# A change to a kernel

A Trainium2 kernel in Tile. Each change is traced through the code before it is run; then its result is given, and at the end why.

## The inputs

From the reference program:

~~~python
D_MODEL = 1024
BATCH = 1
SEQ = 512
DEPTH = 2
CHUNK = 64
Q_BLOCK = 128
N_A_LAYERS = DEPTH // 2
N_B_LAYERS = DEPTH - N_A_LAYERS
SSM_GROUP = 16
N_GROUPS = D_MODEL // SSM_GROUP
SSM_STATE = 64
HEAD_DIM = 64
N_HEADS = D_MODEL // HEAD_DIM
D_FF = 2816
CONV_W = 3
EPS = 1e-6
DT_MIN = 1e-3
DT_MAX = 1e-1
kernel_name = "yoco_s5_stickbreak_hybrid"
_drawn_inputs = setup_inputs
def setup_inputs(seed: int = 0) -> dict:
    key = jax.random.key(seed)
    ks = iter(jax.random.split(key, 32))
    def nrm(shape, scale):
        return scale * jax.random.normal(next(ks), shape, jnp.float32)
    def gain(shape):
        return 1.0 + nrm(shape, 0.02)
    d, f = D_MODEL, D_FF
    na, nb = N_A_LAYERS, N_B_LAYERS
    G, P, H = N_GROUPS, SSM_STATE, SSM_GROUP
    n_idx = jnp.arange(P, dtype=jnp.float32)
    x = nrm((BATCH, SEQ, d), 1.0)
    a_norm = gain((na, d))
    a_w_in = nrm((na, d, d), d ** -0.5)
    a_lam_re = -0.5 + nrm((na, G, P), 0.01)
    a_lam_im = math.pi * n_idx + nrm((na, G, P), 0.01)
    a_b_re = nrm((na, G, P, H), (2 * H) ** -0.5)
    a_b_im = nrm((na, G, P, H), (2 * H) ** -0.5)
    a_c_re = nrm((na, G, H, P), P ** -0.5)
    a_c_im = nrm((na, G, H, P), P ** -0.5)
    a_d = nrm((na, d), 1.0)
    a_log_dt = jax.random.uniform(next(ks), (na, G), jnp.float32, math.log(DT_MIN), math.log(DT_MAX))
    a_w_glu = nrm((na, d, 2 * d), d ** -0.5)
    kv_norm = gain((d,))
    w_kv = nrm((d, 2 * d), d ** -0.5)
    k_norm = gain((HEAD_DIM,))
    b_norm = gain((nb, d))
    b_w_q = nrm((nb, d, d), d ** -0.5)
    b_q_norm = gain((nb, HEAD_DIM))
    b_w_o = nrm((nb, d, d), d ** -0.5)
    ffn_norm = gain((DEPTH, d))
    ffn_w_up = nrm((DEPTH, d, 2 * f), d ** -0.5)
    ffn_conv_w = nrm((DEPTH, CONV_W, f), CONV_W ** -0.5)
    ffn_conv_b = nrm((DEPTH, f), 0.02)
    ffn_w_down = nrm((DEPTH, f, d), f ** -0.5)
    return {"x": x, "a_norm": a_norm, "a_w_in": a_w_in, "a_lam_re": a_lam_re, "a_lam_im": a_lam_im,
            "a_b_re": a_b_re, "a_b_im": a_b_im, "a_c_re": a_c_re, "a_c_im": a_c_im, "a_d": a_d,
            "a_log_dt": a_log_dt, "a_w_glu": a_w_glu, "kv_norm": kv_norm, "w_kv": w_kv, "k_norm": k_norm,
            "b_norm": b_norm, "b_w_q": b_w_q, "b_q_norm": b_q_norm, "b_w_o": b_w_o,
            "ffn_norm": ffn_norm, "ffn_w_up": ffn_w_up, "ffn_conv_w": ffn_conv_w,
            "ffn_conv_b": ffn_conv_b, "ffn_w_down": ffn_w_down}
def setup_inputs(seed=0):
    import zlib
    import numpy as np
    out = dict(_drawn_inputs(seed))
    spreads = {}
    factors = {'a_norm': 5.938,
     'a_lam_re': 8.0,
     'kv_norm': 5.124,
     'k_norm': 8.0,
     'b_norm': 8.0,
     'b_q_norm': 8.0,
     'ffn_norm': 2.875,
     'ffn_conv_b': 4.198}
    for name, (base, spread) in spreads.items():
        noise = np.random.default_rng([zlib.crc32(name.encode()), seed]).standard_normal(out[name].shape)
        drawn = base * np.exp(spread * noise) if base else spread * noise
        out[name] = __import__('jax').numpy.asarray(drawn.astype(out[name].dtype))
    for name, factor in factors.items():
        out[name] = (out[name] * factor).astype(out[name].dtype)
    return out
~~~

## The kernel

This version passes the check below. Parts that the changes do not touch are left out, as marked.

~~~python
import math
from contextlib import ExitStack
import concourse.bass as bass
import concourse.tile as tile
from concourse import mybir
from concourse.masks import make_identity
F32 = mybir.dt.float32
F32R = mybir.dt.float32r
BF16 = mybir.dt.bfloat16
AF = mybir.ActivationFunctionType
ALU = mybir.AluOpType
PSUM = bass.MemoryType.PSUM
P = 128
T = 512
D = 1024
DC = D // P
FF = 2816
FC = FF // P
NH = 16
HD = 64
EPS = 1e-6
LINE = 16
def lined(make, shape, dt, **kw):
    n = math.prod(shape[1:])
    if n % LINE == 0:
        return make(shape, dt, **kw)
    t = make([shape[0], -(-n // LINE) * LINE], dt, **kw)[:, :n]
    return t if len(shape) == 2 else t.rearrange("p (a b) -> p a b", b=shape[2])
SQ_DVE = (True, False, True)
class Env:
    def __init__(self, ctx, tc):
        self.tc = tc
        self.nc = tc.nc
        self.sb = ctx.enter_context(tc.tile_pool(name="sb", bufs=1))
        self.pp = ctx.enter_context(tc.tile_pool(name="pp", bufs=1, space=PSUM))
# ... lines 36 to 38 left out
        self.ident = self.tile([P, P], F32, "ident")
        make_identity(nc, self.ident)
        self.ones = self.tile([P, P], F32, "ones")
        nc.vector.memset(self.ones, 1.0)
        self.epst = self.tile([P, 1], F32, "epst")
        nc.vector.memset(self.epst, EPS)
        self.h = self.tile([P, DC, T], F32, "hT")
        self.hT = [self.h[:, i] for i in range(DC)]
    def tile(self, shape, dt, tag, bufs=1):
        self.n += 1
        return lined(self.sb.tile, shape, dt, name=f"t{self.n}_{tag}", tag=tag, bufs=bufs)
    def scope(self, name):
        return self.tc.tile_pool(name=name, bufs=1, reuse_waits="tile")
    def pt(self, pool, shape, dt, tag, bufs=1):
        self.n += 1
        return lined(pool.tile, shape, dt, name=f"p{self.n}_{tag}", tag=tag, bufs=bufs)
    def bank(self, i=None):
        if i is None:
            i = self.bi
            self.bi = (self.bi + 1) % 8
        self.n += 1
        return self.pp.tile([P, T], F32, name=f"b{self.n}_{i}", tag=f"b{i}", bufs=1)
class WStream:
    RAW, OUT = 3, 3
    def __init__(self, env, plan):
        self.e = env
        self.plan = plan
        self.raw = {}
        self.half = {}
        self.done = {}
        self.ld = 0
        self.sp = 0
        self.i = 0
        self.look = self.OUT - 1
    def _load(self, i):
        ap, nk, nc_, gain = self.plan[i][:4]
        t = self.e.tile([P, nk, nc_], F32, "wraw", self.RAW)
        self.e.nc.sync.dma_start(t, ap.rearrange("(k p) c -> p k c", p=P))
        self.raw[i] = t
    def ahead(self, n):
        while self.ld < n:
            self._load(self.ld)
            self.ld += 1
    def split(self, n):
        while self.sp < n:
            self.high(self.sp)
            self.low(self.sp)
    def high(self, i):
        e, nc = self.e, self.e.nc
        ap, nk, nc_, gain = self.plan[i][:4]
        t = self.raw.pop(i)
        hi = e.tile([P, nk, nc_], F32R, "whi", self.OUT)
        if gain is None:
            nc.scalar.copy(hi, t)
        else:
            for k in range(nk):
                nc.scalar.activation(hi[:, k], t[:, k], AF.Copy, scale=gain[:, k : k + 1])
        self.half[i] = t, hi
    def low(self, i):
        e, nc = self.e, self.e.nc
        ap, nk, nc_, gain = self.plan[i][:4]
        eng = nc.gpsimd if len(self.plan[i]) > 4 and self.plan[i][4] else nc.vector
        t, hi = self.half.pop(i)
        lo = e.tile([P, nk, nc_], F32R, "wlo", self.OUT)
        if gain is None:
# ... lines 104 to 111 left out
    def take(self):
        i = self.i
        self.i += 1
        n = len(self.plan)
        while self.ld < min(n, i + self.look + self.RAW - 1):
            if self.ld - self.sp >= self.RAW:
                self.split(self.sp + 1)
            self.ahead(self.ld + 1)
        self.split(min(n, i + self.look))
        return self.done.pop(i)
def split_x(e, srcs, gain, tag="x"):
    nc = e.nc
    hi = [e.tile([P, T], F32R, f"{tag}hi{i}") for i in range(len(srcs))]
    lo = [e.tile([P, T], F32R, f"{tag}lo{i}") for i in range(len(srcs))]
    for i, s in enumerate(srcs):
        split_one(e, s, hi[i], lo[i], None if gain is None else gain[:, i : i + 1])
    return hi, lo
def split_one(e, s, hi, lo, gain=None):
    nc = e.nc
    if gain is None:
        nc.scalar.copy(hi, s)
        nc.vector.tensor_tensor(out=lo, in0=s, in1=hi, op=ALU.subtract)
    else:
        nc.scalar.activation(hi, s, AF.Copy, scale=gain)
        nc.vector.scalar_tensor_tensor(out=lo, in0=s, scalar=gain, in1=hi, op0=ALU.mult, op1=ALU.subtract)
def exp_ln_tables(e):
    nc = e.nc
    e.tc.keep_in_program_order(nc.scalar.add_instruction(
        mybir.InstLoadActFuncSet(name=nc.get_next_instruction_name(), act_func_set_id=6, ins=[], outs=[])))
def rsqrt_act(e, out, ms, shape, tag):
    nc = e.nc
    y = e.tile(shape, F32, f"{tag}y")
    t = e.tile(shape, F32, f"{tag}t")
    nc.scalar.activation(y, ms, AF.Ln)
    nc.scalar.activation(y, y, AF.Exp, scale=-0.5)
    nc.vector.tensor_tensor(out=t, in0=y, in1=y, op=ALU.mult)
    nc.vector.scalar_tensor_tensor(out=t, in0=t, scalar=-0.5, in1=ms, op0=ALU.mult, op1=ALU.mult)
    nc.vector.scalar_tensor_tensor(out=out, in0=t, scalar=1.5, in1=y, op0=ALU.add, op1=ALU.mult)
def rsqrt(*args):
    for _ in rsqrt_steps(*args):
        pass
def rsqrt_steps(e, out, ms, shape, tag):
    v = e.nc.vector
    i = e.tile(shape, mybir.dt.int32, f"{tag}i")
    t = e.tile(shape, F32, f"{tag}t")
    yield v.tensor_scalar(
        out=i, in0=ms.bitcast(mybir.dt.int32), scalar1=-0.5, scalar2=1597463007.0, op0=ALU.mult, op1=ALU.add)
    y = i.bitcast(F32)
    for k in range(4):
        yield v.tensor_tensor(out=t, in0=y, in1=y, op=ALU.mult)
        yield v.scalar_tensor_tensor(out=t, in0=t, scalar=-0.5, in1=ms, op0=ALU.mult, op1=ALU.mult)
        o = out if k == 3 else y
        yield v.scalar_tensor_tensor(out=o, in0=t, scalar=1.5, in1=y, op0=ALU.add, op1=ALU.mult)
def sum_sq(e, pool, srcs, v=True):
    nc = e.nc
    acc = e.pt(pool, [P, T], F32, "ssacc")
    for i, s in enumerate(srcs):
        t = e.pt(pool, [P, T], F32, "sstmp", 2) if i else acc
        nc.scalar.activation(t, s, AF.Square)
        if i:
            (nc.vector if v else nc.gpsimd).tensor_tensor(out=acc, in0=acc, in1=t, op=ALU.add)
    return acc
def rstd_cols(e, acc, bank=None):
    nc = e.nc
    ps = e.bank(bank)
    for tb in range(4):
        nc.tensor.matmul(ps[:, tb : tb + 1], acc[:, tb * P : (tb + 1) * P], e.ones[:, 0:1], start=True, stop=True)
    ms = e.tile([P, 4], F32, "rsms")
    nc.vector.tensor_scalar(out=ms, in0=ps[:, 0:4], scalar1=1.0 / D, scalar2=EPS, op0=ALU.mult, op1=ALU.add)
    r = e.tile([P, 4], F32, "rstd4", 2)
    rsqrt(e, r, ms, [P, 4], "rs")
    return r
def rstd_rows(e, pool, r, bank=None):
    nc = e.nc
    dg = e.pt(pool, [P, 4, P], F32, "fv", 2)
    for tb in range(4):
        nc.vector.tensor_scalar(out=dg[:, tb], in0=e.ident, scalar1=r[:, tb : tb + 1], scalar2=None, op0=ALU.mult)
    ps = e.bank(bank)
    nc.tensor.matmul(ps, e.ones, dg.rearrange("p a b -> p (a b)"), start=True, stop=True)
    out = e.pt(pool, [P, T], F32, "rsrow")
    nc.scalar.copy(out, ps)
    return out
def mm3(nc, ps, whi, wlo, xhi, xlo, start, stop):
    nc.tensor.matmul(ps, whi, xhi, start=start, stop=False)
    nc.tensor.matmul(ps, whi, xlo, start=False, stop=False)
    nc.tensor.matmul(ps, wlo, xhi, start=False, stop=stop)
def fm_chunk(e, ws, ps, pieces, xhi, xlo):
    k = 0
    tot = sum(pieces)
    for nk in pieces:
        whi, wlo = ws.take()
        for j in range(nk):
            mm3(e.nc, ps, whi[:, j], wlo[:, j], xhi[k], xlo[k], k == 0, k == tot - 1)
            k += 1
# ... lines 206 to 221 left out
LAST_DOWN = ((2, 3, 6, 7), (4, 5, 0, 1))
TURN_H = (3, 6, 9, 12)
def turn_h(e, i):
    pss = [e.bank(6 + j) for j in range(2)]
    for j, ps in enumerate(pss):
        for tb in range(4):
            c = slice(tb * P, (tb + 1) * P)
            e.nc.tensor.transpose(ps[:, c], e.hT[2 * i + j][:, c], e.ident)
    for j, ps in enumerate(pss):
        e.nc.scalar.copy(e.hT[2 * i + j], ps)
def ffn(e, ws, gain, cw, cb, out=None):
    nc = e.nc
# ... lines 234 to 292 left out
def attn_plan(w_kv, w_q, gkv, gb):
    plan = []
    for g in range(4):
        for w, c0, gain in ((w_kv, 0, gkv), (w_q, 0, gb), (w_kv, D, gkv)):
            for k in (0, 4):
                plan.append((w[k * P : (k + 4) * P, c0 + g * 256 : c0 + (g + 1) * 256], 4, 256, gain[:, k : k + 4]))
    return plan
def wo_plan(w_o):
    plan = []
    for a, b in WO_PARTS[:-1]:
        n = D // (b - a)
        plan += [(w_o[a * P : b * P, c : c + n], b - a, n, None) for c in range(0, D, n)]
    return plan + [(w_o[i * P : (i + 1) * P], 1, D, None) for i in range(*WO_PARTS[-1])]
def attn_consts(e, pool):
    nc = e.nc
    c = {}
    c["identr"] = e.pt(pool, [P, P], F32R, "identr")
    nc.vector.tensor_copy(c["identr"], e.ident)
    c["edge"] = e.pt(pool, [P, T], F32, "edge")
    nc.gpsimd.memset(c["edge"], 0.0)
    nc.gpsimd.affine_select(
        out=c["edge"], in_=c["edge"], compare_op=ALU.not_equal, fill=1.0, base=T - P - 1, pattern=[[-1, T]],
        channel_multiplier=1)
    return c
MAIN_RATIO = 0.792
WO_RATIO = 0.743
TURNS = tuple((head, kind) for head in range(2) for kind in ("k", "q"))
PAIR = (
# ... lines 321 to 323 left out
LAST_BANKS = 6
DIRECT = 4
WO_PARTS = ((0, 4), (4, 6), (6, 8))
ZB = 3
WB = 7
SB = 1
RB = 2
KB = 1
class Attention:
# ... lines 333 to 351 left out
    def t(self, shape, dt, tag, bufs=1):
        self.e.n += 1
        return lined(self.pool.tile, shape, dt, name=f"a{self.e.n}_{tag}", tag=tag, bufs=bufs)
    def project(self, g):
        e, nc, ws = self.e, self.nc, self.ws
        for i, kind in enumerate(("k", "q", "v")):
# ... lines 358 to 377 left out
            else:
                raw = self.t([P, 16, HD], F32, "raw", RB)
                for b in range(2):
                    nc.scalar.copy(raw[:, 8 * b : 8 * b + 8].rearrange("p a b -> p (a b)"), pss[b])
                kh = self.t([P, 16, HD], F32, "kh", KB)
                nc.scalar.activation(kh, raw, AF.Square)
                ms = self.t([P, 4, 4], F32, "hms")
                flat = lambda t: t.rearrange("p a b -> p (a b)")
                nc.vector.tensor_reduce(out=flat(ms), in_=kh, axis=mybir.AxisListType.X, op=ALU.add)
                nc.vector.tensor_tensor(
                    out=ms, in0=ms, in1=self.r4sq.unsqueeze(2).broadcast_to([P, 4, 4]), op=ALU.mult)
                nc.vector.tensor_scalar(out=ms, in0=ms, scalar1=EPS, scalar2=None, op0=ALU.add)
                f = self.t([P, 4, 4], F32, "hf")
                rsqrt(e, flat(f), flat(ms), [P, 16], "hr")
                nc.vector.tensor_tensor(
                    out=f, in0=f, in1=self.r4.unsqueeze(2).broadcast_to([P, 4, 4]), op=ALU.mult)
                kh = self.t([P, 16, HD], F32, "kh", KB)
                nc.vector.tensor_tensor(
                    out=kh, in0=raw, in1=flat(f).unsqueeze(2).broadcast_to([P, 16, HD]), op=ALU.mult)
                if kind == "q":
                    nc.gpsimd.tensor_tensor(
                        out=kh, in0=kh, in1=self.grow.unsqueeze(1).broadcast_to([P, 16, HD]), op=ALU.mult)
                ks = self.t([P, 16, 2, HD], F32R, f"{kind}s", SB)
                nc.scalar.copy(ks[:, :, 0], kh)
                nc.vector.tensor_tensor(out=ks[:, :, 1], in0=kh, in1=ks[:, :, 0], op=ALU.subtract)
                self.st[g, kind] = ks
            yield
    def zbank(self):
        b = self.e.bank(2 + self.zb % ZB)
        self.zb += 1
        return b
    def tbank(self):
        b = self.e.bank((5, 7)[self.tb % 2])
        self.tb += 1
        return b
    def steps(self, pair):
# ... lines 414 to 417 left out
        def tr(hh, kind):
# ... lines 419 to 424 left out
            if kind == "q":
                q[hh] = self.t([P, T], F32R, "fmq", 4)
                nc.scalar.copy(q[hh], ps)
            else:
                a, b = (t[:, P:] for t in self.kpad[h])
                nc.vector.tensor_copy(a, ps)
                nc.scalar.copy(b[:HD], ps[HD:])
                nc.vector.tensor_copy(b[HD:], ps[:HD])
        def z(ps, o, hh, qb, start):
            lo = o - P if qb == 0 else o
            k0 = 0 if qb == 0 else P
            n = max((qb + 1) * P, 256)
            h = (2 * pair + hh) % 4
            for i, k in enumerate(self.kpad[h]):
                nc.tensor.matmul(
                    ps[:, lo : lo + n], q[hh][:, qb * P : (qb + 1) * P], k[:, k0 : k0 + n],
                    start=start and i == 0, stop=i == 1, skip_group_check=True)
# ... lines 442 to 464 left out
        def tstep(u):
# ... lines 466 to 475 left out
            for i in order:
                hh, qb, kb = blocks[i]
                v, o = place[hh, qb]
                o += kb * P
                m = nc.tensor.transpose(ps[:, i * P : (i + 1) * P], w[v][:, o : o + P], e.ident)
                if i != order[0]:
                    e.tc.keep_in_program_order(m)
            wt[u] = self.t([P, T], F32, "wt", 4)
            nc.scalar.copy(wt[u], ps)
        pv = []
        def pvmm(hh, kb, u, o, first=False, last=False, pin=True):
            if not pv:
                pv.append(e.bank(6))
            n = T - kb * P
            h = (2 * pair + hh) % 4
            m = nc.tensor.matmul(
                pv[0][hh * HD : (hh + 1) * HD, kb * P :], self.v[g][:, kb, h * HD : (h + 1) * HD], wt[u][:, o : o + n],
                start=first, stop=last, skip_group_check=True)
            if pin:
                e.tc.keep_in_program_order(m)
        def pstep(u):
# ... lines 497 to 504 left out
            else:
# ... lines 506 to 511 left out
                else:
                    hi, lo = (e.tile([P, T], F32R, f"x{n}{pair}") for n in ("hi", "lo"))
# ... lines 514 to 516 left out
    def schedule(self):
        S = {0: self.steps(0)}
# ... lines 519 to 534 left out
def wo_part(e, ws, o, pairs, last):
# ... lines 536 to 538 left out
    def add(d, ps):
        nc.vector.tensor_tensor(out=e.hT[d], in0=ps, in1=e.hT[d], op=ALU.add)
    if not last:
        for i in pairs:
# ... lines 543 to 545 left out
            hi[i] = e.tile([P, T], F32R, f"xhi{i}")
            lo[i] = e.tile([P, T], F32R, f"xlo{i}")
# ... lines 548 to 552 left out
                ps = e.bank(d % 2)
                col = slice((d - c) * P, (d - c + 1) * P)
                for j, i in enumerate(pairs):
                    mm3(nc, ps, whi[:, j, col], wlo[:, j, col], hi[i], lo[i], j == 0, j == len(pairs) - 1)
                    yield
                add(d, ps)
    else:
        w = {}
        for d0, d1 in ((0, LAST_BANKS), (LAST_BANKS, DC)):
            pss = [e.bank(d) for d in range(d0, d1)]
            for j, i in enumerate(pairs):
                if i not in w:
                    while i >= len(o):
                        yield
                    hi[i], lo[i] = o[i]
                    w[i] = ws.take()
                whi, wlo = w[i]
                for d, ps in zip(range(d0, d1), pss):
                    col = slice(d * P, (d + 1) * P)
                    mm3(nc, ps, whi[:, 0, col], wlo[:, 0, col], hi[i], lo[i], j == 0, j == len(pairs) - 1)
                    yield
                    if j == len(pairs) - 1:
                        add(d, ps)
def attention(e, ws, grow, r4=None):
    nc = e.nc
    with e.tc.tile_pool(name="attn", bufs=1, reuse_waits="tile") as pool:
        xhi, xlo = split_x(e, e.hT, None)
        if r4 is None:
            r4 = rstd_cols(e, sum_sq(e, pool, e.hT, False), 7)
        c = attn_consts(e, pool)
        a = Attention(e, pool, ws, c, grow, xhi, xlo, r4)
        for _ in a.project(0):
            pass
        side = a.schedule()
        n = main = 0
        for g in range(1, 4):
            for _ in a.project(g):
                main += 1
                while n < main * MAIN_RATIO:
                    next(side, None)
                    n += 1
        n = main = 0
        for lo, hi in WO_PARTS:
            last = hi == DC
            while len(a.o) < (lo + 1 if last else hi):
                next(side)
            for _ in wo_part(e, ws, a.o, range(lo, hi), last):
                main += 1
                while n < main * WO_RATIO:
                    next(side, None)
                    n += 1
G = 64
NP = 32
L = 8
C = T // L
TWO_PI = 2.0 * math.pi
INV_2PI = 1.0 / TWO_PI
MAGIC = 12582912.0
PI_A = 6.28125
PI_B = 0.0019350051879882812
PI_C = TWO_PI - PI_A - PI_B
PI_LIM = 3.1415925
GLU_PASSES = ((0, 4, 256), (4, 4, 256))
WIN_POOL = (1, 4)
ROT_POOL = 2
TAB_BUFS = 1
START_MANUAL = {mybir.EngineType.PE, mybir.EngineType.Activation, mybir.EngineType.DVE}
START = (
    "warm 4", "chain 20", "warm 6", "gains", "sq 0", "chain 1", "sq 1", "x 0", "sq 3", "high 0", "chain 9", "x 1",
    "x 2", "whi 0", "low 0", "high 1", "chain 2", "sq 2", "hT 1", "hT 0", "high 2", "x 3", "x 4", "wlo 0",
    "chain 5", "p 1", "chain 4", "low 1", "chain 1", "low 2", "chain 4", "high 3", "p 1", "x 5", "sq 7", "low 3",
    "p 3", "chain 7", "whi 1", "high 4", "high 5", "hT 2", "wlo 1", "low 4", "p 1", "hT 3", "x 6", "p 2", "x 7",
    "chain 10", "sq 5", "high 6", "sq 4", "sq 6", "high 7", "low 5", "hT 4", "bc", "p 1", "low 6", "st0", "whi 2",
    "chain 4", "p 3", "low 7", "hT 6", "hT 5", "st 1", "alt 3", "bc", "alt 3", "bc", "alt 1", "p 3",
    "alt 20", "wlo 2", "look 2", "p 1", "bc", "alt 1", "hT 7",
)
ST_BANK = 6
EXP_BANK = 7
G_BANK = 7
LAG_BANKS = ((1, 1), (6, 6), (6, 6), (6, 6))
P_BANKS = ((0, 1), (6, 0), (0, 1), (0, 1))
BC_BANKS = (4, 5, 4, 5)
X_BANKS = (2, 3, 4, 5, 6, 7, 2, 3)
GLU_POOL = (True, False)
ORDER = (
    10, "turn 0 0", 1, "weights 0 0", "weights 0 1", "rotations 0", 3, "vectors 0", "turn_weights 0 0", "lags 0 0",
    "turn_weights 0 1", 1, "turn_lags 0 0", "turn 0 1", "outs 0 1", "inject 0 0", "inject 0 1", "states 0", "lags 0 1",
    "weights 1 0", 1, "turn_lags 0 1", 3, "toeplitz 0 0", 1, "outs 0 0", 3, "toeplitz 0 1", 5, "turn 1 0", "turn 1 1",
    "output 0 0", "weights 1 1", 1, "outs 1 0", "output 0 1", "rotations 1", "turn_output 0 0", "outs 1 1",
    "turn_weights 1 0", 1, "turn_output 0 1", "turn_weights 1 1", "inject 1 0", "inject 1 1", "states 1", "lags 1 0",
    1, "vectors 1", "turn_lags 1 0", "lags 1 1", 2, "weights 2 0", "turn_lags 1 1", "toeplitz 1 0", "toeplitz 1 1", 9,
    "turn 2 0", "turn 2 1", "output 1 0", 2, "turn_weights 2 0", "output 1 1", "weights 2 1", "outs 2 0",
    "turn_output 1 0", "rotations 2", 1, "turn_output 1 1", "outs 2 1", "turn_weights 2 1", "inject 2 0", "inject 2 1",
    "states 2", "lags 2 0", 2, "vectors 2", "weights 3 0", "turn_lags 2 0", "lags 2 1", 2, "turn 3 0", "vectors 3",
    "turn_lags 2 1", "toeplitz 2 0", "toeplitz 2 1", "turn 3 1", 6, "weights 3 1", "output 2 0", 2, "turn_weights 3 0",
    "output 2 1", "outs 3 0", "rotations 3", 2, "turn_output 2 0", "turn_weights 3 1", "outs 3 1", "inject 3 0",
    "inject 3 1", "states 3", 2, "turn_output 2 1", "lags 3 0", 2, "turn_lags 3 0", "lags 3 1", 4, "turn_lags 3 1",
    "toeplitz 3 0", "toeplitz 3 1", 12, "output 3 0", 4, "turn_output 3 0", "output 3 1", 4, "turn_output 3 1",
)
def win_plan(w_in):
    return [(w_in[k * P : (k + 4) * P, q * 256 : (q + 1) * 256], 4, 256, None, (q, k) > WIN_POOL) for q in range(4) for k in (0, 4)]
def glu_plan(w_glu):
    return [
        (w_glu[k * P : (k + nk) * P, c0 + c : c0 + c + n], nk, n, None, GLU_POOL[i])
        for i, (k, nk, n) in enumerate(GLU_PASSES) for c in range(0, D, n) for c0 in (D, 0)]
def flat(t):
    n = len(t.shape) - 1
    names = "abcd"[:n]
    return t.rearrange(f"p {' '.join(names)} -> p ({' '.join(names)})")
def rev_angle(e, pool, r, ang, shape, tag):
    v = e.nc.vector
    n = e.pt(pool, shape, F32, f"{tag}n")
    yield v.tensor_scalar(out=n, in0=ang, scalar1=INV_2PI, scalar2=MAGIC, op0=ALU.mult, op1=ALU.add)
    yield v.tensor_scalar(out=n, in0=n, scalar1=-MAGIC, scalar2=None, op0=ALU.add)
    src = ang
    for c in (PI_A, PI_B, PI_C):
        yield v.scalar_tensor_tensor(out=r, in0=n, scalar=-c, in1=src, op0=ALU.mult, op1=ALU.add)
        src = r
    yield v.tensor_scalar(out=r, in0=r, scalar1=PI_LIM, scalar2=-PI_LIM, op0=ALU.min, op1=ALU.max)
def exact_exp(e, pool, out, x, shape, tag, bank=None):
    v = e.nc.vector
    if bank is None:
        c = e.pt(pool, shape, F32, f"{tag}c")
    else:
        c = e.bank(bank)[:, 0 : shape[1] * shape[2]].rearrange("p (a b) -> p a b", a=shape[1])
    n = e.pt(pool, shape, F32, f"{tag}n")
    r = e.pt(pool, shape, F32, f"{tag}r")
    i = e.pt(pool, shape, mybir.dt.int32, f"{tag}i")
    yield v.tensor_scalar(out=c, in0=x, scalar1=-87.0, scalar2=88.0, op0=ALU.max, op1=ALU.min)
    yield v.tensor_scalar(out=n, in0=c, scalar1=1.0 / math.log(2.0), scalar2=MAGIC, op0=ALU.mult, op1=ALU.add)
    yield v.tensor_scalar(out=n, in0=n, scalar1=-MAGIC, scalar2=None, op0=ALU.add)
    hi = 0.693145751953125
    yield v.scalar_tensor_tensor(out=r, in0=n, scalar=-hi, in1=c, op0=ALU.mult, op1=ALU.add)
    yield v.tensor_scalar(out=i, in0=n, scalar1=127.0, scalar2=8388608.0, op0=ALU.add, op1=ALU.mult)
    yield v.scalar_tensor_tensor(out=r, in0=n, scalar=hi - math.log(2.0), in1=r, op0=ALU.mult, op1=ALU.add)
    yield v.tensor_scalar(out=c, in0=r, scalar1=1.0 / 5040.0, scalar2=None, op0=ALU.mult)
    for k in (720.0, 120.0, 24.0, 6.0, 2.0, 1.0):
        yield v.scalar_tensor_tensor(out=c, in0=c, scalar=1.0 / k, in1=r, op0=ALU.add, op1=ALU.mult)
    yield v.scalar_tensor_tensor(out=out, in0=c, scalar=1.0, in1=i.bitcast(F32), op0=ALU.add, op1=ALU.mult)
def cmul_steps(eng, tmp, o_re, o_im, a, b):
    for o, x, y, op in ((o_re, 0, 1, ALU.subtract), (o_im, 1, 0, ALU.add)):
        t1, t2 = tmp()
        yield eng.tensor_tensor(out=t1, in0=a[0], in1=b[x], op=ALU.mult)
        yield eng.tensor_tensor(out=t2, in0=a[1], in1=b[y], op=ALU.mult)
        yield eng.tensor_tensor(out=o, in0=t1, in1=t2, op=op)
def cmul(*args):
    run(cmul_steps(*args))
def run(steps):
    for _ in steps:
        pass
def alternate(*chains):
    chains = list(chains)
    while chains:
        for c in list(chains):
            try:
                yield next(c)
            except StopIteration:
                chains.remove(c)
class S5:
    def __init__(self, e, pool, ws):
        self.e, self.nc, self.pool, self.ws = e, e.nc, pool, ws
        self.kt, self.w1, self.up, self.u, self.tab, self.pv, self.gl, self.part, self.ktt = ({} for _ in range(9))
        self.ghi, self.glo = [], []
    def t(self, shape, dt, tag, bufs=1):
        return self.e.pt(self.pool, shape, dt, tag, bufs)
    def load(self, tmp, a_norm, x, lam_re, lam_im, log_dt, b_re, b_im, c_re, c_im, a_d):
        e, nc = self.e, self.nc
        self.slab = e.pt(tmp, [P, 2048], F32, "slab")
        self.xt = [e.pt(tmp, [P, D], F32, f"xt{j}") for j in range(4)]
        nrow = self.nrow = e.pt(tmp, [2 * DC, P], F32, "nrow")
        rows = self.rows = e.pt(tmp, [P, P], F32, "rows")
        ldt = self.ldt = e.pt(tmp, [96, 2], F32, "ldt")
        dma = nc.sync.dma_start
        dma(ldt[64:96], log_dt.rearrange("(q a) -> q a", a=2))
        dma(rows[0:32], lam_re.rearrange("(q a) p -> q (a p)", a=2))
        dma(rows[32:64], lam_im.rearrange("(q a) p -> q (a p)", a=2))
        xv = x.rearrange("(m i) d -> i m d", i=4)
# ... lines 730 to 745 left out
    def consts(self, tmp):
        e, nc = self.e, self.nc
        self.eye = self.t([P, 16], F32, "eye")
        nc.vector.tensor_reduce(
            out=self.eye, in_=e.ident.rearrange("p (b h) -> p h b", h=16), axis=mybir.AxisListType.X, op=ALU.add)
        self.iota = self.t([P, 16], F32, "iota")
        ii = e.pt(tmp, [P, 16], mybir.dt.int32, "iotai")
# ... lines 753 to 755 left out
        self.swap = e.pt(tmp, [P, P], F32, "swap")
        nc.gpsimd.tensor_copy(self.swap.rearrange("p (k c) -> p k c", k=2), e.ident.rearrange("p (c k) -> p k c", k=2))
        self.hpi = self.t([P, 1], F32, "hpi")
        nc.gpsimd.memset(self.hpi, math.pi / 2)
# ... lines 760 to 763 left out
        for t in self.tz + self.cm[0] + self.cm[1]:
            nc.gpsimd.memset(t, 0.0)
        self.vl = [self.t([P, 8, P], F32, f"vl{k}") for k in range(2)]
        self.s = [[self.t([P, 8, C], F32, f"s{i}{g}") for g in range(2)] for i in range(2)]
        for t in self.s[0] + self.s[1]:
            nc.gpsimd.memset(t[:, :, 0:1], 0.0)
    def steps(self, t):
        return t.rearrange("p (i k c) -> p k i c", i=4, k=2)
    def gains(self):
        e, nc = self.e, self.nc
        ps = e.bank(6)
        nc.tensor.transpose(ps[:, 0 : 2 * DC], self.nrow, e.ident[0 : 2 * DC, 0 : 2 * DC])
        self.gain = self.t([P, 2 * DC], F32, "gain")
        nc.vector.tensor_copy(self.gain, ps[:, 0 : 2 * DC])
        self.skip = self.t([P, DC, 16], F32, "skip")
        K = [P, DC, 16]
        nc.gpsimd.tensor_tensor(
            out=self.skip, in0=self.eye.unsqueeze(1).broadcast_to(K), in1=self.gain[:, DC:].unsqueeze(2).broadcast_to(K),
            op=ALU.mult)
        self.xhi, self.xlo, self.xps = [], [], []
    def turn_x(self, d):
        ps = self.e.bank(X_BANKS[d])
        for j in range(4):
            self.nc.tensor.transpose(
                ps[:, j * P : (j + 1) * P].rearrange("p (k c) -> p c k", k=2), self.xt[j][:, d * P : (d + 1) * P],
                self.e.ident)
        self.xps.append(ps)
    def high(self, d):
        hi = self.e.tile([P, T], F32R, f"xhi{d}")
        self.nc.scalar.activation(hi, self.xps[d], AF.Copy, scale=self.gain[:, d : d + 1])
        self.xhi.append(hi)
    def low(self, d):
        lo = self.e.tile([P, T], F32R, f"xlo{d}")
        self.nc.vector.scalar_tensor_tensor(
            out=lo, in0=self.xps[d], scalar=self.gain[:, d : d + 1], in1=self.xhi[d], op0=ALU.mult, op1=ALU.subtract)
        self.xlo.append(lo)
    def residual(self, d):
        self.nc.scalar.copy(self.e.hT[d].rearrange("p (c j) -> p j c", j=L), self.steps(self.xps[d]))
    def squares(self, tmp, h, j):
        sq = self.e.pt(tmp, [P, 512], F32, "sq")
        self.nc.scalar.activation(
            sq, self.xt[j][:, 512 * h : 512 * h + 512], AF.Square, accum_out=self.ss[:, h, j : j + 1])
    def stats(self):
        e, nc = self.e, self.nc
        self.r4 = self.t([P, 4], F32, "r4")
        m = self.t([P, 4], F32, "ms")
        yield nc.vector.tensor_tensor(out=m, in0=self.ss[:, 0], in1=self.ss[:, 1], op=ALU.add)
        ps = e.bank(ST_BANK)
        nc.tensor.matmul(ps[:, 0:4], self.swap, m, start=True, stop=True)
        yield nc.vector.tensor_scalar(out=m, in0=ps[:, 0:4], scalar1=1.0 / D, scalar2=EPS, op0=ALU.mult, op1=ALU.add)
        yield from rsqrt_steps(e, self.r4, m, [P, 4], "rs")
    def params(self, tmp):
        e, nc = self.e, self.nc
        S = [P, NP]
# ... lines 818 to 823 left out
        ps = e.bank(7)
        nc.tensor.transpose(ps[:, 0:96], self.rows[0:96], e.ident[0:96, 0:96])
        lam = e.pt(tmp, [P, 3, NP], F32, "lam")
        yield nc.vector.tensor_copy(flat(lam), ps[:, 0:96])
        den = e.pt(tmp, S, F32, "den")
        sq = e.pt(tmp, N2, F32, "sqd")
# ... lines 830 to 874 left out
        def factor():
            t1, t2 = (e.pt(tmp, S, F32, n) for n in ("f1", "f2"))
            yield ts(out=am, in0=self.are_[:, 1], scalar1=-1.0, scalar2=None, op0=ALU.add)
            for o, x, y, op in ((fre, am, self.aim_[:, 1], ALU.add), (fim, self.aim_[:, 1], am, ALU.subtract)):
                yield tt(out=t1, in0=x, in1=lam[:, 0], op=ALU.mult)
                yield tt(out=t2, in0=y, in1=lam[:, 1], op=ALU.mult)
                yield tt(out=o, in0=t1, in1=t2, op=op)
                yield tt(out=o, in0=o, in1=den, op=ALU.mult)
        def powers():
            k = 1
            while k < L:
                o = slice(k + 1, 2 * k + 1)
                yield from cmul_steps(
                    nc.vector, lambda: (g1[:, 0:k], g2[:, 0:k]), self.are_[:, o], self.aim_[:, o],
                    (bc(self.are_[:, k], k), bc(self.aim_[:, k], k)), (self.are_[:, 1 : k + 1], self.aim_[:, 1 : k + 1]))
                k *= 2
        def rounding():
            yield ts(out=n16, in0=n16, scalar1=MAGIC, scalar2=-MAGIC, op0=ALU.add, op1=ALU.add)
            gp(out=a16, in0=a16, in1=n16, op=ALU.subtract)
            gp(out=a16, in0=a16, in1=l16, op=ALU.add)
        yield from alternate(powers(), factor(), rounding())
        lim_ = PI_LIM / TWO_PI
        yield ts(out=a16, in0=a16, scalar1=lim_, scalar2=-lim_, op0=ALU.min, op1=ALU.max)
        nc.scalar.activation(n16, a16, AF.Abs)
        nc.scalar.activation(self.e_s, a16, AF.Sin, scale=TWO_PI)
        nc.scalar.activation(self.e_c, n16, AF.Sin, scale=-TWO_PI, bias=self.hpi)
        gps = e.bank(G_BANK).rearrange("p (k l q) -> p k l q", k=2, l=L)
        self.gre, self.gim = gps[:, 0], gps[:, 1]
        yield from cmul_steps(
            nc.vector, lambda: (g1, g2), self.gre[:, ::-1], self.gim[:, ::-1],
            (bc(fre, L), bc(fim, L)), (self.are_[:, 0:L], self.aim_[:, 0:L]))
    def turn_bc(self):
        e, nc = self.e, self.nc
        self.b = [self.t([P, NP, 16], F32, f"b{k}") for k in range(2)]
        self.c = [self.t([P, NP, 16], F32, f"c{k}") for k in range(2)]
        for i, (t, rows) in enumerate(((self.b, slice(0, 64)), (self.c, slice(64, P)))):
            for half in range(2):
                ps = e.bank(BC_BANKS[2 * i + half])
                for h in range(8):
                    hh = 8 * half + h
                    cols = slice(hh * P, hh * P + P) if i else bass.DynSlice(hh, P, step=16)
                    nc.tensor.transpose(ps[:, h * 64 : (h + 1) * 64], self.slab[rows, cols], e.ident[rows, rows])
                v = ps.rearrange("p (h k q) -> p k q h", h=8, k=2)
                for k in range(2):
                    nc.scalar.activation(
                        t[k][:, :, 8 * half : 8 * half + 8], v[:, k], AF.Copy, scale=-1.0 if i and k else 1.0)
                yield
    def project(self, q):
        e, nc, ws = self.e, self.nc, self.ws
        pss = [e.bank(b) for b in P_BANKS[q]]
        reg = [pss[j // 2][:, (j % 2) * 256 : (j % 2) * 256 + 256] for j in range(4)]
        for piece in range(2):
            whi, wlo = ws.take()
            for jj in range(4):
                k = 4 * piece + jj
                for j in range(4):
                    xh = self.xhi[k][:, j * P : (j + 1) * P]
                    xl = self.xlo[k][:, j * P : (j + 1) * P]
                    st = k == 0 and j % 2 == 0
                    nc.tensor.matmul(reg[j], xh, whi[:, jj], start=st, stop=False, skip_group_check=True)
                    nc.tensor.matmul(reg[j], xh, wlo[:, jj], start=False, stop=False, skip_group_check=True)
                    nc.tensor.matmul(reg[j], xl, whi[:, jj], start=False, stop=k == 7, skip_group_check=True)
                    if j % 2:
                        self.reg = reg
                        yield
    def read(self, q):
        reg = self.reg
        up = self.up[q] = self.t([C, 16, L, 16], F32, "up")
        for j in (0, 4, 1, 5, 2, 6, 3, 7):
            i, k = j % 4, j // 4
            pp = slice(C * k, C * k + C)
            self.nc.scalar.activation(
                up[:, :, j], reg[i][pp].rearrange("p (g h) -> p g h", h=16), AF.Copy, scale=self.r4[pp, i : i + 1])
    def turn(self, q, half):
        e, nc = self.e, self.nc
        if half == 0:
            self.u[q] = self.t([P, 16, C], F32, f"u{q % 3}")
        ps = e.bank(2)
        for i in range(8):
            nc.tensor.transpose(ps[:, i * C : (i + 1) * C], flat(self.up[q][:, 8 * half + i]), e.ident[0:C, 0:C])
        nc.scalar.copy(flat(self.u[q][:, 8 * half : 8 * half + 8]), ps)
    def tmp(self, shape):
        return lambda: (self.t(shape, F32, "tt1", 2), self.t(shape, F32, "tt2", 2))
    def weights(self, q, half):
        W = [P, 4, L, 16]
        w1 = self.w1[q, half] = [self.t(W, F32, f"w1{k}", 3) for k in range(2)]
        sl = slice(8 * q + 4 * half, 8 * q + 4 * half + 4)
        gb = [g[:, :, sl].rearrange("p l q -> p q l").unsqueeze(3).broadcast_to(W) for g in (self.gre, self.gim)]
        bb = [b[:, sl].unsqueeze(2).broadcast_to(W) for b in self.b]
        cmul(self.nc.vector, self.tmp(W), w1[0], w1[1], gb, bb)
        for g in range(2):
            pp = slice(64 * g, 64 * g + 64)
            for k in range(2):
                self.nc.scalar.copy(self.cm[half][k][pp, :, g], self.c[k][pp, sl])
    def turn_weights(self, q, half):
        e, nc = self.e, self.nc
        for k in range(2):
            ps = e.bank(3 - k)
            for i in range(4):
                nc.tensor.transpose(ps[:, i * P : (i + 1) * P], flat(self.w1[q, half][k][:, i]), e.ident)
            nc.scalar.copy(flat(self.vl[k][:, 4 * half : 4 * half + 4]), ps)
    def rotations(self, q):
        K = [P, 8, 8, 8]
        tab = self.tab[q] = [self.t(K, F32, f"tab{k}", TAB_BUFS) for k in range(2)]
        s2 = slice(8 * q, 8 * q + 8)
        hi = [x[:, s2, 8:16].unsqueeze(3).broadcast_to(K) for x in (self.e_c, self.e_s)]
        lo = [x[:, s2, 0:8].unsqueeze(2).broadcast_to(K) for x in (self.e_c, self.e_s)]
        if q < ROT_POOL:
            cmul(self.nc.vector, self.tmp(K), tab[0], tab[1], hi, lo)
        else:
            cmul(self.nc.gpsimd, lambda: (self.t(K, F32, "tp1"), self.t(K, F32, "tp2")), tab[0], tab[1], hi, lo)
    def lags(self, q, half):
        e, nc = self.e, self.nc
        w1 = self.w1.pop((q, half))
        sl = slice(8 * q + 4 * half, 8 * q + 4 * half + 4)
        cm = self.cm[half]
        ps = e.bank(LAG_BANKS[q][half])
        for k in range(2):
            for i in range(4):
                nc.tensor.matmul(
                    ps[32 * i : 32 * i + 32, 0:P], flat(cm[k][:, i]), flat(w1[k][:, i]), start=k == 0, stop=False,
                    skip_group_check=True)
        nc.tensor.matmul(
            ps[:, P - 16 : P], e.ident, self.skip[:, 2 * q + half], start=False, stop=True, skip_group_check=True)
        ktt = self.ktt[q, half] = self.t([P, P], F32, "ktt", 2)
        nc.scalar.copy(ktt, ps[:, 0:P])
    def turn_lags(self, q, half):
        e, nc = self.e, self.nc
        ps = e.bank(LAG_BANKS[q][half])
        nc.tensor.transpose(ps[:, 0:P], self.ktt.pop((q, half)), e.ident)
        kt = self.t([P, 8, 16], F32, "kt", 4)
        nc.scalar.copy(flat(kt), ps[:, 0:P])
        self.kt[q, half] = kt
    def toeplitz(self, q, half):
        kt = self.kt.pop((q, half))
        for i in range(L):
            n = 16 * (i + 1)
            self.nc.sync.dma_start(self.tz[half][0:n, i], kt[P - n : P])
    def outs(self, q, half):
        nc = self.nc
        W = [P, 4, L, 16]
        w2d = [self.t(W, F32, f"w2d{k}") for k in range(2)]
        tp = (self.t(W, F32, "tp1"), self.t(W, F32, "tp2"))
        mul = lambda o, a, b: nc.gpsimd.tensor_tensor(out=o, in0=a, in1=b, op=ALU.mult)
        sl = slice(8 * q + 4 * half, 8 * q + 4 * half + 4)
        cr, cn = (c[:, sl].unsqueeze(2).broadcast_to(W) for c in self.c)
        ar, ai = (
            a[:, 1 : L + 1, sl].rearrange("p l q -> p q l").unsqueeze(3).broadcast_to(W) for a in (self.are_, self.aim_))
        mul(tp[0], ar, cr)
        mul(tp[1], ai, cn)
        nc.gpsimd.tensor_tensor(out=w2d[0], in0=tp[0], in1=tp[1], op=ALU.add)
        mul(tp[0], ar, cn)
        mul(tp[1], ai, cr)
        nc.gpsimd.tensor_tensor(out=w2d[1], in0=tp[0], in1=tp[1], op=ALU.subtract)
        for k in range(2):
            for g in range(2):
                nc.sync.dma_start(
                    self.w2[half][64 * k : 64 * k + 64, g].rearrange("p a b -> p (a b)"), flat(w2d[k][64 * g : 64 * g + 64]))
    def inject(self, q, half):
        e, nc = self.e, self.nc
        if half == 0:
            self.pv[q] = [e.bank(4), e.bank(5)]
        for k in range(2):
            for i in range(4 * half, 4 * half + 4):
                for g in range(2):
                    pp = slice(64 * g, 64 * g + 64)
                    nc.tensor.matmul(
                        self.pv[q][k][pp, i * C : (i + 1) * C], self.vl[k][:, i, pp], self.u[q][:, 2 * i + g], start=i == 0,
                        stop=i == 7, skip_group_check=True)
    def states(self, q):
        nc = self.nc
        K = [P, 8, C]
        dec = self.t(K, F32, "dec")
        nc.scalar.copy(dec, self.rmag[:, 8 * q : 8 * q + 8].unsqueeze(2).broadcast_to(K))
        nc.gpsimd.memset(dec[:, :, 0:1], 0.0)
        pv = [t[:, :] for t in self.pv[q]]
        cs, sn = (t.rearrange("p a b c -> p (a b c)") for t in self.tab[q])
        tt = nc.vector.tensor_tensor
        t1, t2 = self.tmp([P, T])()
        tt(out=t1, in0=pv[1], in1=sn, op=ALU.mult)
        tt(out=t2, in0=pv[0], in1=sn, op=ALU.mult)
        for k, (t, op) in enumerate(((t1, ALU.add), (t2, ALU.subtract))):
            tt(out=pv[k], in0=pv[k], in1=cs, op=ALU.mult)
            tt(out=pv[k], in0=pv[k], in1=t, op=op)
            nc.vector.tensor_tensor_scan(pv[k], flat(dec), pv[k], 0.0, ALU.mult, ALU.add)
        w = lambda t: t.rearrange("p (a b) -> p a b", a=8)[:, :, 0 : C - 1]
        t1, t2 = self.tmp([P, T])()
        tt(out=t1, in0=pv[1], in1=sn, op=ALU.mult)
        tt(out=t2, in0=pv[0], in1=sn, op=ALU.mult)
        for k, (t, op) in enumerate(((t1, ALU.subtract), (t2, ALU.add))):
            tt(out=pv[k], in0=pv[k], in1=cs, op=ALU.mult)
            for g in range(2):
                pp = slice(64 * g, 64 * g + 64)
                tt(out=self.s[q % 2][g][64 * k : 64 * k + 64, :, 1:C], in0=w(pv[k])[pp], in1=w(t)[pp], op=op)
    def output(self, q, half):
        e, nc = self.e, self.nc
        u = self.u[q]
        py = e.bank(6)
        for i in range(4):
            pr = 4 * half + i
            for g in range(2):
                o = py[64 * g : 64 * g + 64, i * P : (i + 1) * P]
                nc.tensor.matmul(o, u[:, 2 * pr + g], self.tz[half][:, :, 2 * i + g], start=i == 0, stop=False, skip_group_check=True)
            for g in range(2):
                o = py[64 * g : 64 * g + 64, i * P : (i + 1) * P]
                nc.tensor.matmul(
                    o, self.s[q % 2][g][:, pr], self.w2[half][:, g, i], start=False, stop=i == 3, skip_group_check=True)
        gl = self.gl[q, half] = self.t([C, L, 4, 2, 16], F32, "gl")
        for g in range(2):
            nc.scalar.activation(
                gl[:, :, :, g].rearrange("p i q h -> p q i h"),
                py[64 * g : 64 * g + 64].rearrange("p (q i h) -> p q i h", q=4, i=L), AF.Gelu_apprx_tanh)
    def turn_output(self, q, half):
        e, nc = self.e, self.nc
        gl = self.gl.pop((q, half))
        ps = e.bank(3)
        for i in range(L):
            nc.tensor.transpose(ps[:, i * C : (i + 1) * C], flat(gl[:, i]), e.ident[0:C, 0:C])
        d = 2 * q + half
        hi, lo = self.own[d] if q == 0 else [e.tile([P, T], F32R, f"x{n}{d}") for n in ("hi", "lo")]
        split_one(e, ps, hi, lo)
        self.ghi.append(hi)
        self.glo.append(lo)
    def first_pass(self):
        e, nc, ws = self.e, self.nc, self.ws
        k0, nk, n = GLU_PASSES[0]
        for c in range(0, DC, n // P):
            for k in (1, 0):
                whi, wlo = ws.take()
                for d in range(c, c + n // P):
                    ps = e.bank(d % 2)
                    o = (d - c) * P
                    for j in range(nk):
                        while j >= len(self.ghi):
                            yield
                        mm3(nc, ps, whi[:, j, o : o + P], wlo[:, j, o : o + P], self.ghi[j], self.glo[j], j == 0, j == nk - 1)
                        if j < nk - 1:
                            yield
                    if k:
                        self.part[d] = self.store(d)
                    nc.scalar.copy(self.part[d][k], ps)
                    yield
    def store(self, d):
        if d < 2:
            if d == 0:
                self.p0 = self.t([P, 4, T], F32, "up")
            return [self.p0[:, 2 * d], self.p0[:, 2 * d + 1]]
        if d < 4:
            t = self.t([P, 2, T], F32, f"u{d - 1}")
            return [t[:, 0], t[:, 1]]
        if d < 6:
            v = flat(self.vl[d - 4]).rearrange("p (k t) -> p k t", k=2)
            return [v[:, 0], v[:, 1]]
        return [self.t([P, T], F32, f"w1{k}", 3) for k in range(2)]
    def second_pass(self):
        e, nc, ws = self.e, self.nc, self.ws
# ... lines 1131 to 1149 left out
    def filler(self):
        for q in range(1, 4):
            yield from self.project(q)
            self.read(q)
        yield from self.first_pass()
# ... lines 1155 to 1172 left out
    def warm(self, n):
        ps = self.e.bank(0)
        for _ in range(n):
            self.nc.tensor.matmul(ps[:, 0:P], self.e.ident, self.e.ident, start=True, stop=True)
    def run(self, vectors):
        fill = self.filler()
        self.own = [[self.t([P, T], F32R, f"g{n}{d}") for n in ("hi", "lo")] for d in range(2)]
        self.tmp([P, T])()
        self.read(0)
        for step in ORDER:
# ... lines 1183 to 1185 left out
            else:
                name, *at = step.split()
                if name != "vectors":
                    getattr(self, name)(*map(int, at))
                elif vectors:
                    vectors(self.pool, *map(int, at))
        for _ in fill:
            pass
def s5(e, ws, a_norm, x, lam_re, lam_im, log_dt, b_re, b_im, c_re, c_im, a_d, vectors=None):
    with e.scope("s5") as pool:
        s = S5(e, pool, ws)
        E = mybir.EngineType
        with e.scope("s5a") as tmp:
            with e.tc.manual_schedule(engines=START_MANUAL):
                chain = s.start(tmp, a_norm, x, lam_re, lam_im, log_dt, b_re, b_im, c_re, c_im, a_d)
            run(chain)
        with e.tc.manual_schedule(engines={E.PE}):
            with e.scope("s5b") as s.pool:
                s.run(vectors)
                s.second_pass()
_INS = [
# ... lines 1207 to 1210 left out
_OUTS = [((1, T, D), "float32")]
class Vectors:
    def __init__(self, e, a):
        self.e, self.a = e, a
        self.va, self.vb, self.vc = (e.tile([P, n], F32, t) for t, n in (("va", 32), ("vb", 110), ("vc", 66)))
        self.gr = [e.tile([P, HD], F32, f"grow{i}") for i in range(2)]
        self.cw = [self.vb[:, 44:110].rearrange("p (k f) -> p k f", k=3), self.vc.rearrange("p (k f) -> p k f", k=3)]
        self.cb = [self.vb[:, 0:22], self.vb[:, 22:44]]
    def load(self, pool, i):
        e, a, nc = self.e, self.a, self.e.nc
        if i > 0:
            t, r, n = self.rows
            ps = e.bank(3)
            nc.tensor.transpose(ps[:, 0:n], r[0:n], e.ident[0:n, 0:n])
            nc.vector.tensor_copy(t, ps[:, 0:n])
        if i < 3:
# ... lines 1227 to 1260 left out
def kernel(**inputs):
# ... lines 1262 to 1266 left out
    for name in _INS:
        v = _np.ascontiguousarray(inputs[name])
        arrays[f"in_{name}_dram"] = v
        args[name] = nc.dram_tensor(f"in_{name}_dram", v.shape, mybir.dt.from_np(v.dtype), kind="ExternalInput").ap()
    outs = []
    for i, (shape, dtype) in enumerate(_OUTS):
        dt = mybir.dt.from_np(_np.dtype(dtype))
        outs.append(nc.dram_tensor(f"out_{i}_dram", shape, dt, kind="ExternalOutput").ap())
    with tile.TileContext(nc, schedule_with_timeline_sim=True) as tc:
        trunk(tc, args, outs[0])
    r = _run(nc, [arrays], core_ids=[0])
    return r.results[0]["out_0_dram"]
~~~

## The check

Each version is built for the chip and then run in the instruction-level simulator with its race detector on. The run must end, and the outputs must be finite and agree with the reference within bounds. A version can fail by a data race, a semaphore race, a deadlock, NaN or inf, wrong values, a read of memory that it has not written, or a refusal by the build. The simulator fills memory that was never written with NaN and refuses most reads of bytes that still belong to an earlier tile. Tile gives a tile its slot at its first write; tiles of one tag take their slots in the order in which the code first writes them, while other ready work may be reordered; a deadlock over slots is found when the kernel is built.

## Change 1, to the kernel above

~~~diff
--- before.py
+++ after.py
@@ -629,25 +629,28 @@
 ST_BANK = 6
 EXP_BANK = 7
 G_BANK = 7
-LAG_BANKS = ((1, 1), (6, 6), (6, 6), (6, 6))
+LAG_BANKS = ((1, 3), (6, 6), (6, 6), (6, 6))
 P_BANKS = ((0, 1), (6, 0), (0, 1), (0, 1))
 BC_BANKS = (4, 5, 4, 5)
 X_BANKS = (2, 3, 4, 5, 6, 7, 2, 3)
 GLU_POOL = (True, False)
 ORDER = (
-    10, "turn 0 0", 1, "weights 0 0", "weights 0 1", "rotations 0", 3, "vectors 0", "turn_weights 0 0", "lags 0 0",
-    "turn_weights 0 1", 1, "turn_lags 0 0", "turn 0 1", "outs 0 1", "inject 0 0", "inject 0 1", "states 0", "lags 0 1",
-    "weights 1 0", 1, "turn_lags 0 1", 3, "toeplitz 0 0", 1, "outs 0 0", 3, "toeplitz 0 1", 5, "turn 1 0", "turn 1 1",
-    "output 0 0", "weights 1 1", 1, "outs 1 0", "output 0 1", "rotations 1", "turn_output 0 0", "outs 1 1",
-    "turn_weights 1 0", 1, "turn_output 0 1", "turn_weights 1 1", "inject 1 0", "inject 1 1", "states 1", "lags 1 0",
-    1, "vectors 1", "turn_lags 1 0", "lags 1 1", 2, "weights 2 0", "turn_lags 1 1", "toeplitz 1 0", "toeplitz 1 1", 9,
-    "turn 2 0", "turn 2 1", "output 1 0", 2, "turn_weights 2 0", "output 1 1", "weights 2 1", "outs 2 0",
-    "turn_output 1 0", "rotations 2", 1, "turn_output 1 1", "outs 2 1", "turn_weights 2 1", "inject 2 0", "inject 2 1",
-    "states 2", "lags 2 0", 2, "vectors 2", "weights 3 0", "turn_lags 2 0", "lags 2 1", 2, "turn 3 0", "vectors 3",
-    "turn_lags 2 1", "toeplitz 2 0", "toeplitz 2 1", "turn 3 1", 6, "weights 3 1", "output 2 0", 2, "turn_weights 3 0",
-    "output 2 1", "outs 3 0", "rotations 3", 2, "turn_output 2 0", "turn_weights 3 1", "outs 3 1", "inject 3 0",
-    "inject 3 1", "states 3", 2, "turn_output 2 1", "lags 3 0", 2, "turn_lags 3 0", "lags 3 1", 4, "turn_lags 3 1",
-    "toeplitz 3 0", "toeplitz 3 1", 12, "output 3 0", 4, "turn_output 3 0", "output 3 1", 4, "turn_output 3 1",
+    10, "turn 0 0", 1, "weights 0 0", "weights 0 1", "rotations 0", 3, "vectors 0", "turn_weights 0 0 0", "lags 0 0",
+    "turn_weights 0 0 1", 1, "turn_weights 0 1 0", "turn_lags 0 0", 1, "turn_weights 0 1 1", "outs 0 1", "inject 0 0",
+    "turn 0 1", 1, "inject 0 1", "states 0", "lags 0 1", "weights 1 0", 1, "turn_lags 0 1", 2, "toeplitz 0 0", 1,
+    "outs 0 0", 3, "toeplitz 0 1", 4, "turn 1 0", 1, "turn 1 1",
+    "output 0 0", "weights 1 1", 1, "turn_weights 1 0 0", "outs 1 0", 1, "turn_weights 1 0 1", "output 0 1",
+    "rotations 1", "turn_output 0 0", "turn_weights 1 1 0", "outs 1 1", 1, "turn_weights 1 1 1", "inject 1 0",
+    "inject 1 1", "states 1", "turn_output 0 1", "lags 1 0", 1, "vectors 1", "turn_lags 1 0", "lags 1 1", 1,
+    "weights 2 0", "turn_lags 1 1", "toeplitz 1 0", "toeplitz 1 1", 4, "turn 2 0", 1, "turn 2 1",
+    "output 1 0", "weights 2 1", 1, "turn_weights 2 0 0", "outs 2 0", 1, "turn_weights 2 0 1", "output 1 1",
+    "rotations 2", "turn_output 1 0", "turn_weights 2 1 0", "outs 2 1", 1, "turn_weights 2 1 1", "inject 2 0",
+    "inject 2 1", "states 2", "turn_output 1 1", "lags 2 0", 2, "vectors 2", "turn_lags 2 0", "lags 2 1", 5,
+    "weights 3 0", "turn_lags 2 1", "toeplitz 2 0", "toeplitz 2 1", "turn 3 0", 1, "turn 3 1", "vectors 3",
+    "output 2 0", "weights 3 1", 1, "turn_weights 3 0 0", "outs 3 0", 1, "turn_weights 3 0 1", "output 2 1",
+    "rotations 3", "turn_output 2 0", "turn_weights 3 1 0", "outs 3 1", 1, "turn_weights 3 1 1", "inject 3 0",
+    "inject 3 1", "states 3", "turn_output 2 1", "lags 3 0", 2, "turn_lags 3 0", "lags 3 1", 3, "turn_lags 3 1",
+    "toeplitz 3 0", "toeplitz 3 1", 8, "output 3 0", 3, "turn_output 3 0", "output 3 1", 3, "turn_output 3 1",
 )
 def win_plan(w_in):
     return [(w_in[k * P : (k + 4) * P, q * 256 : (q + 1) * 256], 4, 256, None, (q, k) > WIN_POOL) for q in range(4) for k in (0, 4)]
@@ -966,13 +969,12 @@
             pp = slice(64 * g, 64 * g + 64)
             for k in range(2):
                 self.nc.scalar.copy(self.cm[half][k][pp, :, g], self.c[k][pp, sl])
-    def turn_weights(self, q, half):
+    def turn_weights(self, q, half, k):
         e, nc = self.e, self.nc
-        for k in range(2):
-            ps = e.bank(3 - k)
-            for i in range(4):
-                nc.tensor.transpose(ps[:, i * P : (i + 1) * P], flat(self.w1[q, half][k][:, i]), e.ident)
-            nc.scalar.copy(flat(self.vl[k][:, 4 * half : 4 * half + 4]), ps)
+        ps = e.bank(2)
+        for i in range(4):
+            nc.tensor.transpose(ps[:, i * P : (i + 1) * P], flat(self.w1[q, half][k][:, i]), e.ident)
+        nc.scalar.copy(flat(self.vl[k][:, 4 * half : 4 * half + 4]), ps)
     def rotations(self, q):
         K = [P, 8, 8, 8]
         tab = self.tab[q] = [self.t(K, F32, f"tab{k}", TAB_BUFS) for k in range(2)]
@@ -985,7 +987,7 @@
             cmul(self.nc.gpsimd, lambda: (self.t(K, F32, "tp1"), self.t(K, F32, "tp2")), tab[0], tab[1], hi, lo)
     def lags(self, q, half):
         e, nc = self.e, self.nc
-        w1 = self.w1.pop((q, half))
+        w1 = self.w1[q, half]
         sl = slice(8 * q + 4 * half, 8 * q + 4 * half + 4)
         cm = self.cm[half]
         ps = e.bank(LAG_BANKS[q][half])
@@ -1044,7 +1046,7 @@
     def states(self, q):
         nc = self.nc
         K = [P, 8, C]
-        dec = self.t(K, F32, "dec")
+        dec = self.t(K, F32, "dec", 2)
         nc.scalar.copy(dec, self.rmag[:, 8 * q : 8 * q + 8].unsqueeze(2).broadcast_to(K))
         nc.gpsimd.memset(dec[:, :, 0:1], 0.0)
         pv = [t[:, :] for t in self.pv[q]]
~~~

### Trace

**Step 1. The hunks.**
- `LAG_BANKS[0]` goes from (1, 1) to (1, 3): PSUM bank 3 for `lags 0 1` and `turn_lags 0 1`.
- `ORDER` is rearranged: `turn_weights` takes a third index, filler counts change, and several `turn`, `turn_output` and `inject` steps move.
- `turn_weights(q, half, k)` does one k and always uses bank 2.
- `lags` reads `self.w1[q, half]` without `pop`.
- `dec` gets two slots, one more [P, 8, 64] F32, 2048 bytes per partition.

**Step 2. Filler counts.** The integer branch of `run` is left out; it is read as that many advances of `fill`, which the old list confirms below. `project` yields when `j % 2`: 2 pieces × 4 jj × 2 = 16 yields. So advance 17 runs `read(1)` and opens project(2), 33 runs `read(2)`, and 49 runs `read(3)` and starts `first_pass`. The old list reaches 49 just before `turn 3 0`.
New running sums: 10, 11, 14 (`lags 0 0`), 15 (`turn_lags 0 0`), 16, 17 (after `turn 0 1`), 18, 20, 21, 24, 28 (`turn 1 0`), 29, 30, 31, 32, 33 (after `lags 1 0`), 34, 38 (`turn 2 0`), 39, 40, 41, 42, 44, 49, then `turn 3 0`, 50, `turn 3 1`. Every `self.up[q]` exists when `turn` reads it: 28 > 17, 38 > 33, and 49 precedes `turn 3 0`.

**Step 3. Does the single `up` slot block PE?** `read(1)` overwrites `up[0]`, so both turns of q = 0 must precede it. `"turn 0 1", 1` puts the last read before advance 17. `up[1]` is read at 28 and 29, before 33; `up[2]` at 38 and 39, before 49. `p0` takes the tag at advance 52, after `turn 3 1` at 50. No PE wait points forward.

**Step 4. Accumulators left open across other users of their bank.** project(1) holds banks 6 and 0 for advances 1 to 16; bank 6 is next used by `output 0 0` at 29. project(2) holds 0 and 1 from 17 to 32. `lags 0 0` and `turn_lags 0 0` use bank 1 at 14 and 15, before it opens. `lags 0 1` now falls after 17: in bank 1 its first write would wait for matmuls behind it on PE. `LAG_BANKS[0][1] = 3` closes that. From 33 to 48, project(3) uses 0 and 1, while later lags use 6.

**Step 5. Is bank 3 free for the lag tile?** Its other users include `turn_output`, `Vectors.load` for i > 0, and the starting `X_BANKS` tiles. Between `lags 0 1` and `turn_lags 0 1` lie `weights 1 0` and one project advance in 6/0/1, none in 3. Within `lags`, `start=k == 0` opens each of four quadrants separately, and the identity matmul adds on columns 112 to 127 with the bits set. This agrees with the Trainium skill's PSUM page, where clearing is per bank and quadrant. Nothing in this clearing depends on the bank's number.

**Step 6. `turn_weights` in bank 2.** Each call makes four transposes, then one copy of all 512 columns. The next bank-2 tile waits for that copy. `inject 0 0` reads `self.vl[k]` half 0; `turn_weights 0 0 0` and `0 0 1` precede it. `inject 0 1` reads half 1, filled by `0 1 0` and `0 1 1`. For q = 1, all four calls precede `inject 1 0`, and the first follows `inject 0 1`; q = 2 and q = 3 repeat that. No stale `vl` is read.

**Step 7. `inject` split by `turn 0 1`.** `inject 0 0` reads u columns 0 to 7 for i 0..3, written by `turn 0 0`; `inject 0 1` reads 8 to 15, after `turn 0 1`. Banks 4 and 5 stay open, with `start=i == 0`; the steps between write banks 2, 0 and 1 only, so the groups' bits stay valid.

**Step 8. `w1` lifetime.** `lags 0 0` now stands between the two k of `turn_weights 0 0`; a pop would remove the key, and the plain index leaves it. Keeping a Python reference adds no access, and release depends on accessors. There are three slots: `weights 1 1` reuses (0, 0), last read by `turn_weights 0 0 1`; `weights 2 0` reuses (0, 1), last read by `lags 0 1`; `weights 3 1` reuses (2, 0), last read by `lags 2 0`. All are earlier.

**Step 9. Persistent buffers overwritten in place.** `cm[half]`: `weights 1 1` follows `lags 0 1`; `weights 2 1` follows `lags 1 1`; `weights 3 0` follows `lags 2 0`. `tz`: `toeplitz 1 0` follows `output 0 1`, and `toeplitz 3 1` follows `output 2 1`. `w2`: `outs 1 0` follows `output 0 0`, and `outs 1 1` follows `output 0 1`. `s[0]`: `states 2` follows `output 0 1`. `tab`: `rotations 1` follows `states 0`. Values are kept.

**Step 10. One `gl` slot, with `output q 1` before `turn_output q 0`.** The gelu of (0, 1) waits for PE to read gl (0, 0). PE issues the matmuls of `output 0 1` in bank 6, then `turn_output 0 0`, which needs gl (0, 0) and bank 3, both from earlier work. Only PE is held manually, so the waiting gelu need not stop the scalar copies. `lags 1 0` wants bank 6 after `turn_output 0 1`, so (0, 1) has been evacuated. `output 1 0` needs `turn_output 0 1`, also earlier. No cycle forms.

**Step 11. `turn_output` reusing `xhi{d}`.** d = 2 at count 41 takes the slot that project(3) reads at k = 2, advances 37 and 38; d = 3 at count 42 needs k = 3, at 39 and 40. d ≥ 4 comes after 49. At 49 `ghi` holds four entries, enough for `nk` = 4. `store(3)` takes u2 at advance 72, long after `output 2 1`.

**Step 12. Space for `dec`.** Visible s5b tags in bytes: up 8192, u 12288, tt 8192, w1 12288, tab 4096, tp 4096, ktt 1024, kt 2048, w2d 4096, dec 4096, gl 4096, own 8192; total 72704. The s5 pool comes to about 50560 (vl, s, b, c, tz, w2 at 8192 each for vl, s, tz and w2, with b and c together 8192; powers, angles and small ones the rest). sb is about 88960 (h 16384, weight stream 36864, x halves 32768, others). The sum is 212224, against about 208 KiB = 212992. A `Vectors` row tile of perhaps 512 would still fit. `second_pass`, part of `consts` and the ffn tags are left out, so this is a near fit, not a proof; no printed line exceeds the limit.

**Step 13. Weighing.** No ordering or stale-data fault was found. The riskiest access is `lags 0 1` issued while project(2) holds bank 1; `LAG_BANKS = ((1, 3), ...` closes it. The remaining doubt is the 2 KiB of `dec` in a nearly full SBUF, which would be a build refusal. The forecast is a pass.

Verdict before the run: it passes the check (chance of passing: 78 in 100).

### Result

The version passed the check. It also gave the right result on a Trainium2 chip.

## Why change 1 passed

A near version deadlocked:

~~~text
DeadlockException: Deadlock detected!
Tile p266_vrow_1337 (needed by I-1338, InstDMACopy from kernel.py::1238) is waiting for a slot of tag 'vrow' of pool 's5b' (bufs=1); all of that tag's slots are held by p173_vrow_760.
Tile t263_whi_1324 (needed by I-1325, InstTensorCopy from kernel.py::92) is waiting for a slot of tag 'whi' of pool 'sb' (bufs=3); all of that tag's slots are held by t151_whi_665, t193_whi_872, t215_whi_1027.
Tile t295_wraw_1512 (needed by I-1513, InstDMACopy from kernel.py::76) is waiting for a slot of tag 'wraw' of pool 'sb' (bufs=3); all of that tag's slots are held by t192_wraw_870, t214_wraw_1025, t262_wraw_1322.
[cut]
~~~

From that version to this one:

~~~diff
--- before.py
+++ after.py
@@ -630,5 +630,5 @@
 EXP_BANK = 7
 G_BANK = 7
-LAG_BANKS = ((1, 1), (6, 6), (6, 6), (6, 6))
+LAG_BANKS = ((1, 3), (6, 6), (6, 6), (6, 6))
 P_BANKS = ((0, 1), (6, 0), (0, 1), (0, 1))
 BC_BANKS = (4, 5, 4, 5)
~~~

The easiest place to break is bank 1 while `project(2)` accumulates. `P_BANKS[2]` is (0, 1), `bank` gives each tag one slot, and `manual_schedule(engines={E.PE})` fixes PE order.

Advance 17 opens `project(2)` but reaches only its first `if j % 2:` yield, so j = 0 and 1 write bank 0. Advance 18, j = 2 and 3, first writes bank 1. The new `ORDER` puts `"lags 0 1", "weights 1 0", 1, "turn_lags 0 1"` around it.

With (1, 1), `lags 0 1` could still take bank 1 first and be emptied by `nc.scalar.copy(ktt, ps[:, 0:P])`. Then advance 18 takes it, and `turn_lags 0 1` needs it back. That tile is released only after `read(2)` at advance 33, and the remaining matmuls of `project(2)` that `read(2)` needs stand behind the transpose on PE. In the old `ORDER`, both lag steps came by advance 16.

`LAG_BANKS = ((1, 3), ...` moves both steps to bank 3, which the advance does not touch. The single differing line ties the deadlock to this. The cut message names no bank; the waits on `vrow`, `whi` and `wraw` are likely its consequences behind stalled PE. The first-write slot rule is the check's; the cycle follows from the code.

The trace in hindsight. The forecast was right. Step 4 decided it, by naming the bank change, but with the wrong instruction. "in bank 1 its first write would wait for matmuls behind it on PE" is false of `lags 0 1`: bank 1 is first written at advance 18, so `turn_lags 0 1` waits.

Step 13, "`lags 0 1` issued while project(2) holds bank 1", repeats it. Step 7, "banks 2, 0 and 1 only": advance 17 writes bank 0, not 1. Step 4's "project(2) holds 0 and 1 from 17 to 32" is one advance early for bank 1, which it takes at 18. Step 5's list of bank 3's other users omits, among others, `zbank` and the last `wo_part`, in later attention. Step 10's "`output q 1` before `turn_output q 0`" fails for q = 3.

Step 12 rested on left-out sizes, step 2 on a left-out branch; the pass settles that space suffices.

To carry over. When reordering steps on an engine held in program order, find at which yield an interleaved generator first writes each single-slot bank, and check that no later step uses that bank while writes that the generator's read of that tile needs still stand behind the step.
